# Modulated mLSTM/HGRN mixer layer with top-four routed expert feed-forward

A Trainium2 kernel in Tile, and a series of changes to it. Each change is traced through the code, then its result is given.

The kernel runs one layer on 256 tokens: mixer heads and an output projection into `x1`, then a router that picks four of 32 experts per token. Each expert visit gathers up to 64 token slots from the three BF parts in `hb` with one-hot matmuls, scales them into `xg`, starts the gate and up PSUM banks with bias matmuls from `bgu` in `biases`, and adds the weight products in `products`. `gated`, `act_steps`, `down` and `scatter` then form the activation and add the weighted result into `acc`; `more_slots` serves an expert's remaining tokens. Expert weights arrive by DMAs issued from SP into `chunk` tiles, and for the first expert partly into `scr` and `xr`. Tile orders all engines from the reads and writes it sees; `hmh`, `xr` and `scr` are reused through slices at fixed columns.

## The inputs

The reference program's inputs, by name, type and shape:

~~~text
x: float32 [1, 256, 1024]
c: float32 [1, 1024]
ctx: float32 [1, 256, 1024]
c_ctx: float32 [1024]
w_ada: float32 [1, 1024, 6144]
b_ada: float32 [1, 6144]
norm_mix_pre: float32 [1, 1024]
norm_mix_post: float32 [1, 1024]
norm_ffn_pre: float32 [1, 1024]
norm_ffn_post: float32 [1, 1024]
w_in: float32 [1, 1024, 6672]
b_in: float32 [1, 6672]
conv_w: float32 [1, 3, 3, 1024]
lb_raw: float32 [2, 2, 512]
m_norm: float32 [1, 512]
h_norm: float32 [1, 512]
w_pa: float32 [1, 512, 1024]
w_pb: float32 [1, 512, 1024]
w_out: float32 [1, 1024, 1024]
w_router: float32 [1, 1024, 32]
b_router: float32 [1, 32]
w_gu: float32 [1, 32, 1024, 2048]
b_gu: float32 [1, 32, 2048]
w_dn: float32 [1, 32, 1024, 1024]
b_dn: float32 [1, 32, 1024]
~~~

## The kernel

This version passes the check below. Parts that the changes do not touch are left out, as marked.

~~~python
from contextlib import ExitStack
import concourse.bass as bass
import concourse.tile as tile
from concourse import mybir
from concourse._compat import with_exitstack
F32 = mybir.dt.float32
F32R = mybir.dt.float32r
BF = mybir.dt.bfloat16
I32 = mybir.dt.int32
U32 = mybir.dt.uint32
AF = mybir.ActivationFunctionType
OP = mybir.AluOpType
AX = mybir.AxisListType
PSUM = bass.MemoryType.PSUM
P = 128
D = 1024
KB = 8
T = 256
NTOK = 512
HM = 4
E = 32
CAP = 64
EPS = 1e-6
BIG = 30000.0
NEG = -1e30
LEVELS = (64, 32, 16, 8, 4, 2, 1)
NTERM = 11
MQ, MK, MV, MO = 0, 512, 1024, 1536
HQ, HI, HG, HF = 2048, 2560, 3072, 3584
GA, GB, MG = 4608, 5632, 6656
C_ID, C_TRI, C_IOT, C_ROW, C_CM = 0, 128, 256, 320, 352
C_LM = C_CM + 256
NCONST = C_LM + NTERM * 32
# ... lines 34 to 54 left out
def layer_kernel(ctx: ExitStack, tc, x, ctxt, w_ada, b_ada, n_mix_post, n_ffn_post, w_in, b_in, w_pa, w_pb, w_out,
# ... lines 56 to 61 left out
    def show(name, ap):
        if dbg is not None and name in dbg:
            nc.gpsimd.dma_start(dbg[name], ap)
    def pool(name, space=None, stack=ctx):
        kw = {} if space is None else {"space": space}
        return stack.enter_context(tc.tile_pool(name=name, bufs=1, reuse_waits="tile", **kw))
    def bcast_rows(vec, n):
        return bass.AP(tensor=vec.tensor, offset=vec.offset, ap=[[0, P], [1, n]])
    cp = pool("cp")
    keep = pool("keep")
    ident = cp.tile([P, P], F32, name="ident")
    tri = cp.tile([P, P], BF, name="tri")
    onb = cp.tile([P, P], BF, name="onb")
    idb = cp.tile([P, P], BF, name="idb")
    iot = cp.tile([P, CAP], F32, name="iot")
    ecol = cp.tile([P, E], F32, name="ecol")
    wr_sb = cp.tile([P, KB, E], F32, name="wr_sb")
    s2c = cp.tile([P, KB], F32, name="s2c")
    a2c = cp.tile([P, KB], F32, name="a2c")
    br_sb = cp.tile([P, E], F32, name="br_sb")
    eps = cp.tile([P, 1], F32, name="eps")
    bgu = cp.tile([P, 512], F32, name="bgu")
    yss = cp.tile([P, 16], F32, name="yss")
    nwt = [cp.tile([P, w], F32, name=f"nwt{i}") for i, w in enumerate((2,) * 2 + (1,) * 8 + (16,) * 2 + (2,) * 4)]
    one1 = cp.tile([P, 1], F32, name="one1")
# ... lines 87 to 89 left out
    B_ADA, N_PRE, B_IN, N_FFN = 0, 48, 56, 108
    CONV, LB, MN, HN, COND = 0, 72, 88, 92, 96
    g2n = keep.tile([P, D], F32, name="g2n")
    xr = keep.tile([P, 4 * D], F32, name="xr")
    x1, h2 = (xr[:, i * 2 * D:(i + 1) * 2 * D].rearrange("p (c d) -> p c d", c=2) for i in range(2))
    hmh = keep.tile([P, 4 * 512], F32, name="hmh")
# ... lines 96 to 99 left out
    psm = pst.enter_context(tc.tile_pool(name="psm", bufs=1, space=PSUM, side="right", reuse_waits="tile"))
# ... lines 101 to 103 left out
    ada_sb = ctx.enter_context(tc.tile_pool(name="fa", bufs=1, side="right", reuse_waits="tile")).tile(
        [P, 2, 512], F32, name="ada_sb")
    rpool = lambda name, stack: stack.enter_context(tc.tile_pool(name=name, bufs=1, side="right", reuse_waits="tile"))
    fxh = rpool("fxh", ctx)
    fx, ringr, ring0, ring1, fs = (rpool(n, front) for n in ("fx", "ringr", "ring0", "ring1", "fs"))
    cols = fs.tile([P, 116], F32, name="cols")
    cols2 = fs.tile([P, 112], F32, name="cols2")
    xl = fx.tile([P, KB, NTOK], F32R, name="xl")
    xh = fxh.tile([P, KB, NTOK], F32R, name="xh", tag="c8")
    fps = ExitStack()
    fp = pool("fp", stack=fps)
    qT = fp.tile([P, HM, T], F32, name="qT")
    kT = fp.tile([P, HM, NTOK], F32, name="kT")
    img = [fp.tile([P, 6, 66], F32, name=f"img{i}") for i in range(2)]
    img += [a.rearrange("p (r w) -> p r w", w=66) for a in (g2n[:, 0:396], xr[:, 14 * T:14 * T + 396])]
    cim = [fp.tile([P, 258], F32, name="cim"), g2n[:, 400:658]]
    msk = fp.tile([P, NCONST - C_CM], F32, name="msk")
    cmask = msk[:, 0:256].rearrange("p (d t) -> p d t", d=2)
    lmask = msk[:, 256:].rearrange("p (n t) -> p n t", t=32)
    mgb = fp.tile([P, 2], F32, name="mgb")
    wmg = fp.tile([P, KB, 16], F32, name="wmg")
    bvi = fp.tile([P, 2, 512], F32, name="bvi")
    shc = fp.tile([P, 2, KB], F32, name="shc")
    scc = fp.tile([P, 2, KB], F32, name="scc")
    lb = fp.tile([P, 8], F32, name="lb")
    olb = fp.tile([P, 8], F32, name="olb")
    nb = fp.tile([P, 8], F32, name="nb")
    ss = fp.tile([P, 4], F32, name="ss")
    cs = fp.tile([P, KB, 32], F32, name="cs")
    csig = fp.tile([P, 16], F32, name="csig")
    msum = fp.tile([P, 4, 2], F32, name="msum")
    def raw_tile():
        return ringr.tile([P, 2048], F32, name="w", tag="w", bufs=2)
    hg1 = ExitStack()
    hg2 = ExitStack()
    hqT = hg2.enter_context(tc.tile_pool(name="hqs", bufs=1, side="right", reuse_waits="tile")).tile([P, HM, T], F32, name="hqT")
    st = ExitStack()
    sp = pool("sp", stack=st)
    rows = sp.tile([P, 3 * P + 2], F32, name="rows")
# ... lines 143 to 145 left out
    def ada_cols(i):
        t = sp.tile([P, KB, 512], F32, name="aw", tag="aw", bufs=2)
        for h in range(2):
            nc.sync.dma_start(t[:, :, 256 * h:256 * h + 256], w_ada[:, D * h + 256 * i:D * h + 256 * i + 256]
                              .rearrange("(k p) f -> p k f", p=P))
        return t
# ... lines 152 to 159 left out
    for t_ in img + cim:
        nc.gpsimd.memset(t_, 0.0)
    def ada_load(c0, k):
        w = raw_tile()
        nc.sync.dma_start(w, w_ada[k * P:(k + 1) * P, c0:c0 + 2048])
        return w
    def ada_mm(bank, w, k):
        for j in range(4):
            nc.tensor.matmul(bank[32 * j:32 * j + 32, :], cs[:, k, :], w[:, 512 * j:512 * j + 512],
                             start=(k == 0), stop=(k == KB - 1), skip_group_check=True)
    banks = []
    def mm_bank():
        banks.append("mm" if len(banks) % 3 < 2 or ada_runs else "am")
        return pmm.tile([P, 512], F32, name="mm", tag=banks[-1], bufs=2 if banks[-1] == "mm" else 1)
    def half(w_, k0, nk, c0, n):
        def load(w=None):
            w = raw_tile() if w is None else w
            nc.sync.dma_start(w.rearrange("p (k f) -> p k f", f=n),
                              w_[k0 * P:(k0 + nk) * P, c0:c0 + n].rearrange("(k p) f -> p k f", p=P))
            return w
        return load
    n_split = [0]
    ada_runs = []
    def split_tiles():
        n_split[0] += 1
        return [(ring0, ring1)[n_split[0] % 2].tile([P, 2048], F32R, name="wp", tag=t) for t in ("wh", "wl")]
    def split(w, eng):
        hi, lo = split_tiles()
        with after(last_xs):
            nc.scalar.copy(hi, w)
        with after([] if eng is nc.gpsimd else mods[-1:]):
            eng.tensor_tensor(lo, w, hi.bitcast(F32), op=OP.subtract)
        return hi, lo
    def mm3(o, ls, rs, late):
        n = len(ls)
        for i, (a, b) in enumerate(((0, 0), (0, 1), (1, 0)) if late == 0 else ((0, 0), (1, 0), (0, 1))):
            for k in range(n):
                nc.tensor.matmul(o, ls[k][a], rs[k][b], start=(i + k == 0), stop=(i == 2 and k == n - 1))
    def columns():
        tcol = psm.tile([P, 2, 116], F32, name="tcol", tag="tr", bufs=1)
# ... lines 200 to 210 left out
    def bounds():
        nc.vector.tensor_sub(lb, cols2[:, LB:LB + 8], cols2[:, LB + 8:LB + 16])
        nc.scalar.activation(olb, lb, AF.Sigmoid, scale=-1.0)
        nc.scalar.activation(lb, lb, AF.Sigmoid)
# ... lines 215 to 220 left out
        def finish():
            nc.vector.tensor_mul(t, dst, dst)
            nc.vector.tensor_mul(t, t, a)
            nc.vector.scalar_tensor_tensor(dst, t, 1.5, dst, op0=OP.add, op1=OP.mult)
            return ex
        return finish
    def rstd_of(dst, src, n):
        return rstd_begin(dst, src, n)()
# ... lines 229 to 231 left out
    def after(instructions):
        stack = ExitStack()
        for i_ in () if in_order else instructions:
            stack.enter_context(tc.issue_after(i_.ins))
        return stack
    def exp_table(instructions):
        with after(instructions):
            ld = nc.scalar.preload_act_table_set("natural_log_exp_and_others")
        return after([ld])
    def squares(toks, r, junk, i):
        sqs.append(nc.scalar.activation(junk, toks[:, i], AF.Square, accum_out=ss[:, 2 * r + i:2 * r + i + 1]))
    def normalised(toks, r):
        sl = ss[:, 2 * r:2 * r + 2]
        with after(sqs[-2:]):
            ex = rstd_of(sl, sl, D)
        for i in range(2):
            nc.vector.tensor_scalar(toks[:, i], toks[:, i], sl[:, i:i + 1], None, op0=OP.mult)
        return ex
    def tokens_T(toks, chunks=(0, 1)):
        for i in chunks:
            for g in range(2):
                tp = psm.tile([P, 4, P], F32, name="tp", tag="A", bufs=2)
# ... lines 254 to 260 left out
    def modulate(r, ks=range(KB)):
        sl = slice(r * T, (r + 1) * T)
        pairs = [ks[g:g + 2] for g in range(0, len(ks), 2)]
        def low(ks):
            for k in ks:
                mods.append(nc.vector.tensor_sub(xl[:, k, sl], xs[:, k], xh[:, k, sl].bitcast(F32)))
# ... lines 267 to 274 left out
        low(pairs[-1])
    def win(c0):
        return half(w_in, 0, KB, c0, 256)
    NF = 3
    fw = []
    def load_w(i):
        hl_ = split_tiles() if i < 2 else [sp.tile([P, 2048], F32R, name=n) for n in ("w2h", "w2l")]
        fw.append([a.rearrange("p (k f) -> p k f", k=KB) for a in [win((HQ, HQ + 256, MQ)[i])(None if i < 2 else sp.tile([P, 2048], F32, name="w2"))] + hl_])
    def first_w(u, i):
        w, hi, lo = (a[:, 2 * i:2 * i + 2] for a in fw[u])
        nc.scalar.copy(hi, w)
        nc.gpsimd.tensor_tensor(lo, w, hi.bitcast(F32), op=OP.subtract)
    def ada_a(i):
        bank = psm.tile([P, 512], F32, name="ada", tag="O", bufs=1)
# ... lines 289 to 293 left out
    def ada_b(i, between=lambda: None):
        mt = psm.tile([P, 4, P], F32, name="mt", tag="tr", bufs=1)
# ... lines 296 to 319 left out
    w3p = sp.tile([P, 2, 2048], F32R, name="w3p", tag="aw", bufs=2)
# ... lines 321 to 382 left out
                def blk(j=j, ev=ev):
                    b = mm_bank()
                    cs_ = slice(j * P, (j + 1) * P)
                    mm3(b[:, 0:n], [(h3[:, k, cs_], l3[:, k, cs_]) for k in range(KB)],
                        [(xh[:, k, 0:n], xl[:, k, 0:n]) for k in range(KB)], late)
                    ev(b)
# ... lines 389 to 403 left out
    def ev_hq(j):
        def ev(b):
            nc.scalar.activation(hqT[:, j], b[:, 0:T], AF.Identity, bias=bi(HQ + j * P))
        return ev
    def silu_hq():
        for j in range(2):
            q2 = hqT[:, 2 * j:2 * j + 2]
            sg = hq_.tile([P, 2, T], F32, name="sg", tag="sg", bufs=1)
            with after(last_xs):
                sig.append(nc.scalar.activation(sg, q2, AF.Sigmoid))
            nc.gpsimd.tensor_tensor(q2, q2, sg, op=OP.mult)
    def ev_hf(r):
        def ev(b):
            if r % 4 < 2:
                sig.append(nc.scalar.activation(lf[r], b, AF.Sigmoid, bias=bi(HF + r * P)))
                sig.append(nc.scalar.activation(kk[r], b, AF.Sigmoid, bias=nb[:, r:r + 1], scale=-1.0))
            else:
                nc.scalar.activation(lf[r], b, AF.Identity, bias=bi(HF + r * P))
        return ev
    def ev_hi(cc):
        def ev(b, i):
            nc.vector.tensor_add(hi_sb[:, 2 * i:2 * i + 2, cc * 256:(cc + 1) * 256], b.rearrange("p (c f) -> p c f", c=2),
                                 bvi[:, 1:2, cc * 256:(cc + 1) * 256].to_broadcast([P, 2, 256]))
        return ev
    def log_f(r):
        nc.scalar.activation(lf[r], lf[r], AF.Ln, scale=olb[:, r:r + 1], bias=lb[:, r:r + 1])
        nc.vector.tensor_scalar(kk[r], kk[r], olb[:, r:r + 1], None, op0=OP.mult)
# ... lines 431 to 440 left out
    def hgrn_head(h):
        q = hqT[:, h]
        rl = (h, 4 + h)
        A = hq_.tile([P, 2, T], F32, name="A", tag="A_", bufs=1)
        nc.vector.tensor_tensor_scan(A[:, 0], scm[0], lf[rl[0]][:, 0:T], 0.0, OP.mult, OP.add)
        nc.vector.tensor_tensor_scan(A[:, 1, ::-1], scm[1][:, ::-1], lf[rl[1]][:, 0:T][:, ::-1], 0.0, OP.mult, OP.add)
        G = hq_.tile([P, 2, T], F32, name="G", tag="G_", bufs=1)
# ... lines 448 to 455 left out
        X = xr[:, 0:14 * T].rearrange("p (d l t) -> p d l t", d=2, t=T)
        Y = hq_.tile([P, 2, 4, P], F32, name="Y", tag="Y", bufs=1)
        q2 = q.rearrange("p (c t) -> p c t", c=2)
        ks = hq_.tile([P, T], F32, name="ks", tag="ks", bufs=1)
# ... lines 460 to 492 left out
        tr = psm.tile([P, 2, 2, P], F32, name="trh", tag="tr", bufs=1)
# ... lines 494 to 496 left out
        kt = hq_.tile([P, 2, 2, P], F32, name="kt", tag="kt", bufs=1)
# ... lines 498 to 500 left out
        so = psm.tile([P, 2, P], F32, name="so", tag="O", bufs=1)
# ... lines 502 to 504 left out
        s0 = hq_.tile([P, 2, P], F32, name="s0", tag="s0", bufs=1)
# ... lines 506 to 519 left out
        pt = hq_.tile([P, 4, P], F32, name="pt", tag="pt", bufs=1)
        nc.scalar.activation(pt, pts, AF.Identity)
        for ch in range(2):
            db = psm.tile([P, NTERM, 32], F32, name="db", tag="A", bufs=2)
# ... lines 524 to 531 left out
            dm = hq_.tile([P, NTERM, 32], F32, name="dm", tag="dm", bufs=1)
            nc.vector.tensor_mul(dm, db, lmask)
            ds_ = hq_.tile([P, 32], F32, name="ds_", tag="ds_", bufs=2)
# ... lines 535 to 539 left out
        for ch in range(2):
            o = psm.tile([P, P], F32, name="ho_", tag="O", bufs=1)
# ... lines 542 to 575 left out
    M = {}
    def mlstm_pool():
# ... lines 578 to 581 left out
        for n in ("gi", "gf", "ga", "gb"):
            M[n] = mp.tile([R36, NTOK], F32, name=n + "_", tag=n + "_")
        M["gcol"] = mp.tile([P, 8, R36], F32, name="gcol")
    def gates():
# ... lines 586 to 589 left out
        wz = mp.tile([P, KB, P], F32R, name="wz", tag="wt0")
        wzl = mp.tile([P, KB, P], F32R, name="wzl", tag="wt1")
# ... lines 592 to 624 left out
        tg = psm.tile([P, 8, R36], F32, name="tg", tag="tr", bufs=1)
# ... lines 626 to 630 left out
    def silu_qk():
        while convs:
            convs.pop(0)()
        sg = hq_.tile([P, 2, NTOK], F32, name="csg", tag="Y")
# ... lines 635 to 645 left out
        def ev(b, i):
            bv = bvi[:, 0:1, cc * 256:(cc + 1) * 256].rearrange("p o (h d) -> p o h d", d=P)
            for c2 in range(2):
                nc.vector.tensor_add(v_sb[:, 2 * i + c2, 2 * cc:2 * cc + 2, 0:P],
                                     b[:, c2 * 256:(c2 + 1) * 256].rearrange("p (h d) -> p h d", d=P), bv[:, 0])
        return ev
    def g_col(d, kind, is_ctx, ch, h):
        if d == 0:
            i = ch if is_ctx else 2 + ch
        else:
            i = 2 + ch if is_ctx else ch
        return M["gcol"][:, 4 * kind + i, 32 * d + h:32 * d + h + 1]
    def mlstm_head(h):
        mp = M["mp"]
        sA = psm.tile([P, 2, T], F32, name="sA", tag="A", bufs=2)
        sB = psm.tile([P, 2, T], F32, name="sB", tag="tr", bufs=1)
# ... lines 662 to 666 left out
        nx = mp.tile([P, 2, 3, P], F32, name="nx", tag="nx", bufs=1)
# ... lines 668 to 672 left out
        W = []
        for d in range(2):
            wt = mp.tile([P, 7, P], F32, name="wt", tag=f"wt{d}", bufs=1)
# ... lines 676 to 691 left out
        for tch in range(2):
            o = psm.tile([P, 2, P + 1], F32, name="mo_", tag="O", bufs=1)
# ... lines 694 to 702 left out
            den = mp.tile([P, 2], F32, name="den", tag="den", bufs=2)
            dn2 = mp.tile([P, 2], F32, name="dn2", tag="dn2", bufs=2)
# ... lines 705 to 714 left out
    L = {}
    def late_pool():
        hg2.close()
        L["stack"] = ExitStack()
        lp = L["pool"] = L["stack"].enter_context(tc.tile_pool(name="late", bufs=1, side="right", reuse_waits="tile"))
        M["nm"] = rpool("nmp", M["stack"]).tile([P, 2, HM, T], F32, name="nm")
        L["aT"] = lp.tile([P, 2, 2, HM, T], F32R, name="aT")
        L["moh"] = lp.tile([P, 2, HM, T], F32, name="gmoh")
        L["mo"], L["hg"] = L["moh"][:, 0], L["moh"][:, 1]
        L["ga"], L["gb"] = (xr[:, i * 2 * D:(i + 1) * 2 * D].rearrange("p (k t) -> p k t", t=T) for i in range(2))
        L["g1n"] = lp.tile([P, D], F32, name="g1n")
        L["hj"] = ada_sb[:, 0]
    def ada_rest():
# ... lines 728 to 730 left out
        for hf in range(2):
            b = pmm.tile([P, 512], F32, name="am", tag="am", bufs=1)
# ... lines 733 to 738 left out
    def router_columns():
        t = psm.tile([P, 4, P], F32, name="s2t", tag="tr", bufs=1)
# ... lines 741 to 746 left out
        b = psm.tile([P, E], F32, name="sbp", tag="tr", bufs=1)
# ... lines 748 to 751 left out
    def ada_rows():
# ... lines 753 to 756 left out
        for i, dst, vec in ((0, L["g1n"], n_mix_post[0]), (3, g2n, n_ffn_post[0])):
            nc.sync.dma_start(dst, bass.AP(tensor=dr.tensor, offset=dr.offset + 1024 * i, ap=[[0, P], [1, D]]))
            nrm = M["mp"].tile([P, D], F32, name="nrm", tag="wt1")
            nc.sync.dma_start(nrm, bcast_rows(vec, D))
            nc.vector.tensor_mul(dst, dst, nrm)
    def ev_gate(n, c0, blk):
        def ev(b):
            nc.scalar.activation(L[n][:, blk], b[:, 0:T], AF.Identity, bias=bi(c0 + blk * P))
        return ev
    units = []
    def unit(load, run, before=None, after_=None):
        units.append((load, run, before, after_))
# ... lines 769 to 773 left out
    def to_hgrn():
        silu_hq()
        silu_qk()
        estack.append(exp_table(sig))
        for r in (0, 4, 1, 5):
            log_f(r)
    def first_heads():
        work.extend(hgrn_head(h) for h in (0, 1))
    def to_last():
        step(100)
        last_heads()
    def to_mlstm():
        step(100)
        mlstm_pool()
        work.append(gates())
        step(2)
# ... lines 790 to 797 left out
    def to_late():
        to_mlstm()
        late_pool()
        step(100)
        work.extend(mlstm_head(h) for h in range(HM))
        ada_rows()
    def head_norms():
# ... lines 805 to 823 left out
        for i, (src, gate, nrm) in enumerate(((h_m, gmo, MN), (h_h, ghg, HN))):
            for h in range(HM):
                tr = psm.tile([P, 2, P], F32, name="tra", tag="A", bufs=2)
# ... lines 827 to 843 left out
    def prep(u):
        w = u[0]()
        return split(w, nc.gpsimd if n_split[0] in on_pool else nc.vector)
    def small_loads():
# ... lines 848 to 851 left out
        tmp = hq_.tile([P, 352], F32, name="tmp", tag="Y")
# ... lines 853 to 873 left out
    v_sb = pool("vp", stack=vps).tile([P, 4, HM, P + 1], F32, name="v_sb")
    hp = pool("hp", stack=hg1)
    lfs = [hp.tile([P, 4, NTOK], F32, name=f"lf{i}") for i in range(2)]
    kks = hp.tile([P, 4, NTOK], F32, name="kks")
    lf = [lfs[(r % 4) // 2][:, 2 * (r // 4) + r % 2] for r in range(8)]
    kk = [kks[:, 2 * (r // 4) + r % 2] for r in range(8)]
    hq_ = hg2.enter_context(tc.tile_pool(name="hq_", bufs=1, side="right", reuse_waits="tile"))
    nc.gpsimd.memset(v_sb[:, :, :, P:P + 1], 1.0)
    hi_sb = hq_.tile([P, 4, 512], F32, name="hi_sb")
    scm = [hq_.tile([P, T], F32, name=f"scm{d}") for d in range(2)]
    cons1 = hq_.tile([P, T], F32, name="cons1")
# ... lines 885 to 889 left out
    pts = px.tile([P, 4, P], F32, name="pts", tag="xp")
# ... lines 891 to 893 left out
    NR = 9
    order = [0, 1, 2, 8, 6, 5, 4, 7, 3]
    n_chunk = [0]
    NE = 4
    turn = [(e + E // 2) % E for e in range(E)]
    HV = 12
    HD = 3
    EH = turn[HV]
    def chunk(dtype=F32):
        n_chunk[0] += 1
        i = order[(n_chunk[0] - 1) % len(order)]
        return (wr1 if i < 3 else wr2 if i < 8 else fxh).tile([P, 4096], dtype, name="wc", tag=f"c{i}")
    def rows_of(w, e, r0, n):
        a = w[e, r0:r0 + n * P, :] if type(e) is int else w[bass.ds(e, 1), r0:r0 + n * P, :].rearrange("o r f -> (o r) f")
        return a.rearrange("(k p) f -> p k f", p=P)
    def load_gu(e, i, fill=True):
        t = chunk().rearrange("p (k f) -> p k f", k=2)
        part = lambda j, n=1: nc.sync.dma_start(t[:, j:j + n], rows_of(w_gu, e, (2 * i + j) * P, n))
        if fill:
            part(0, 2)
        return t if fill else (t, part)
    def load_dn(e, i, n=4):
        t = chunk().rearrange("p (k f) -> p k f", k=4)
        for j in range(0, 4, n):
            nc.sync.dma_start(t[:, j:j + n], rows_of(w_dn, e, (4 * i + j) * P, n))
        return t
# ... lines 920 to 922 left out
    def first_gu(i, j):
        if len(gu_first) <= i:
            first_loads[i] = load_gu(turn[0], i, False)
            gu_first.append(first_loads[i][0])
        first_loads[i][1](j)
    def first_merge(i):
        mraw[i] = merges[i]()
# ... lines 930 to 940 left out
    for i, u in enumerate(units[1:], 1):
# ... lines 942 to 945 left out
        for j, blk in enumerate(u[1](*cur)):
# ... lines 947 to 953 left out
            for f, *args in load_at.get((i, j), ()):
                if not gu_first:
# ... lines 956 to 961 left out
                    hb0, hb2 = (rl.tile([P, 2, D], BF, name=n) for n in ("hb0", "hb2"))
# ... lines 963 to 979 left out
    wo = [None] * 4
    def split_out(q_, hl_, eng, w):
        nc.scalar.copy(hl_[0], w)
        eng.tensor_tensor(hl_[1], w, hl_[0].bitcast(F32), op=OP.subtract)
        wo[q_] = [a.rearrange("p (k f) -> p k f", k=KB) for a in hl_]
    def low_part(blk):
        nc.vector.tensor_sub(yl[:, blk], gga[:, blk], yh[:, blk].bitcast(F32))
    t, load_part = load_gu(turn[1], 0, False)
    gu_second = [t]
    def parts_of(blks):
        for blk in blks:
            nc.scalar.copy(yh[:, blk], gga[:, blk])
        for blk in blks:
            low_part(blk)
    def load_out(q_, t):
        nc.sync.dma_start(t.rearrange("p (k f) -> p k f", k=KB),
                          w_out[:, 256 * q_:256 * q_ + 256].rearrange("(k p) f -> p k f", p=P))
# ... lines 997 to 1043 left out
    def terms(ch, q_, part, ks):
# ... lines 1045 to 1048 left out
        for k in ks:
            nc.tensor.matmul(b[:, (q_ % 2) * 256:(q_ % 2) * 256 + 256], (yh, yl)[l][:, k, toks_[ch]], wo[q_][r][:, k],
                             start=(part == 0 and k == 0), stop=(part == 2 and k == KB - 1), skip_group_check=True)
    def leave(ch, hf, between=lambda: None):
        b = banks_[ch, hf]
        nc.scalar.activation(h2[:, ch, halves_[hf]], b, AF.Square, accum_out=ys2[:, ch, hf:hf + 1])
        end = between()
        nc.vector.tensor_mul(ybuf[:, ch, halves_[hf]], b, L["g1n"][:, halves_[hf]])
        return end
    def first_norm(ch):
        r1 = yss[:, ch:ch + 1]
        nc.vector.tensor_add(r1, ys2[:, ch, 0:1], ys2[:, ch, 1:2])
        return rstd_begin(r1, r1, D)
    def residual(ch, hf):
        hs_, r1 = halves_[hf], yss[:, ch:ch + 1]
        nc.vector.scalar_tensor_tensor(x1[:, ch, hs_], ybuf[:, ch, hs_], r1, x1[:, ch, hs_], op0=OP.mult, op1=OP.add)
    def second_norm(ch):
        r2 = yss[:, 2 + ch:3 + ch]
        nc.vector.tensor_add(r2, xs2[:, ch, 0:1], xs2[:, ch, 1:2])
        return rstd_begin(r2, r2, D)
    def squares(ch, hf):
        nc.scalar.activation(ybuf[:, ch, halves_[hf]], x1[:, ch, halves_[hf]], AF.Square, accum_out=xs2[:, ch, hf:hf + 1])
# ... lines 1071 to 1097 left out
    lg = rl.tile([P, 2, E], F32, name="lg")
    top = rl.tile([P, 2, 8], F32, name="top")
    idx = rl.tile([P, 2, 8], U32, name="idx")
    idf = rl.tile([P, 2, 8], F32, name="idf")
    mbf = rl.tile([P, 2, E], BF, name="mbf")
    R = rl.tile([P, 2, E], F32, name="R")
    cnt = rl.tile([P, E], I32, name="cnt")
    cmax = rl.tile([P, 1], I32, name="cmax")
# ... lines 1106 to 1110 left out
    def turned(ch, g):
        tr = psm.tile([P, 4, P], F32, name="trr", tag="A", bufs=2)
        for k in range(4):
            nc.tensor.transpose(tr[:, k], x1[:, ch, (4 * g + k) * P:(4 * g + k + 1) * P], ident)
        return tr
    def logits(ch):
        lT = psm.tile([P, P], F32, name="lT", tag="O", bufs=1)
        for g in range(2):
            for k in range(4):
                nc.tensor.matmul(lT[32 * k:32 * k + 32], wr_sb[:, 4 * g + k], xT[ch][g][:, k], start=(g == 0),
                                 stop=(g == 1), skip_group_check=True)
        return lT
    def logits_back(ch, lT):
        l_sb = trT[:, ch * P:(ch + 1) * P]
        nc.scalar.copy(l_sb, lT)
        lgs[ch] = psm.tile([P, 4, E], F32, name="lgs", tag="tr", bufs=1)
        nc.tensor.transpose(lgs[ch].rearrange("p k e -> p (k e)"), l_sb, ident)
    def select(ch):
        nc.vector.tensor_reduce(lsum[:, ch], lgs[ch].rearrange("p k e -> p e k"), AX.X, OP.add)
        nc.vector.scalar_tensor_tensor(lg[:, ch], lsum[:, ch], yss[:, 2 + ch:3 + ch], br_sb, op0=OP.mult, op1=OP.add)
        nc.vector.max(top[:, ch], lg[:, ch])
        nc.vector.max_index(idx[:, ch], top[:, ch], lg[:, ch])
        nc.vector.tensor_copy(idf[:, ch], idx[:, ch])
        nc.vector.tensor_tensor(eq[:, ch], ecol[:, None, :].to_broadcast([P, 4, E]),
                                idf[:, ch, 0:4, None].to_broadcast([P, 4, E]), op=OP.is_equal)
        with nc.allow_low_precision("sums of at most one 1"):
            nc.vector.tensor_reduce(mbf[:, ch], eq[:, ch].rearrange("p j e -> p e j"), AX.X, OP.add)
    def biases(e, n=CAP, sel=None):
        G = P // n
        W = D // G
        banks = [p_.tile([P, 512], F32, name=t, tag=t, bufs=1 + (t == "sc"))[:, 0:W]
                 for p_, t in (((pb, "pg"), (pb, "pu")) if n == CAP else ((pb, "dn"), (pm, "sc")))]
        sel = pk if sel is None else sel
        for u in range(2):
            for g in range(G):
                j, c0 = divmod(D * u + W * g, 512)
                nc.tensor.matmul(banks[u][n * g:n * g + n, :], sel[:, 4 * e + j:4 * e + j + 1].to_broadcast([P, n]),
                                 bgu[:, c0:c0 + W], start=True, stop=False, skip_group_check=True)
        return banks
    def token_slots(ch):
        nc.vector.tensor_scalar(big[:, ch], mbf[:, ch], -BIG, BIG, op0=OP.mult, op1=OP.add)
        nc.vector.tensor_add(R[:, ch], rk[:, ch], big[:, ch])
        nc.vector.tensor_scalar(oh0[:, ch], iot, R[:, ch, turn[0]:turn[0] + 1], None, op0=OP.is_equal)
    def part(i, ch, hf, eng=nc.scalar):
        d, h, x_, r2 = hb[i][:, ch, halves_[hf]], h2[:, ch, halves_[hf]], x1[:, ch, halves_[hf]], yss[:, 2 + ch:3 + ch]
        if i == 2:
            eng.tensor_tensor(d, h, hb1[:, ch, halves_[hf]], op=OP.subtract)
        elif i == 1:
            nc.scalar.copy(d, h)
        else:
            nc.scalar.activation(d, x_, AF.Identity, scale=r2)
    def rest(ch, hf, eng):
        h, x_, r2, h0 = h2[:, ch, halves_[hf]], x1[:, ch, halves_[hf]], yss[:, 2 + ch:3 + ch], hb0[:, ch, halves_[hf]]
        if eng is nc.vector:
            eng.scalar_tensor_tensor(h, x_, r2, h0, op0=OP.mult, op1=OP.subtract)
        else:
            eng.tensor_scalar(h, x_, r2, None, op0=OP.mult)
            eng.tensor_tensor(h, h, h0, op=OP.subtract)
    def first_tokens(ch):
        for i in range(3):
            for k in range(KB):
                nc.tensor.matmul(xp[:, k], hb[i][:, ch, k * P:(k + 1) * P], oh0[:, ch],
                                 start=(ch == 0 and i == 0 and k == 0), stop=(ch == 1 and i == 2), skip_group_check=True)
    def modulated(xg, xp):
        for k in range(KB):
            nc.scalar.activation(xg[:, k], xp[:, k], AF.Identity, scale=a2c[:, k:k + 1], bias=s2c[:, k:k + 1])
    t00, t01 = turned(0, 0), turned(0, 1)
    end2()
    end1 = leave(1, 1, lambda: first_norm(1))
    pmm_.close()
    pb = pool("pb", PSUM, moe)
# ... lines 1182 to 1195 left out
    end2 = second_norm(1)
    nc.scalar.copy(xT[1][1], t11)
    part(0, 0, 1)
    rest(0, 1, nc.gpsimd)
# ... lines 1200 to 1203 left out
    rk = psm.tile([P, 3, E], F32, name="rk", tag="O", bufs=1)
    xp = px.tile([P, KB, CAP], F32, name="xp", tag="xp")
    nc.tensor.matmul(rk[:, 0], tri, mbf[:, 0], start=True, stop=True)
    banks = biases(turn[0], sel=ident)
# ... lines 1208 to 1214 left out
    token_slots(0)
    nc.tensor.matmul(rk[:, 1], onb, mbf[:, 0], start=True, stop=False)
    nc.tensor.matmul(rk[:, 1], tri, mbf[:, 1], start=False, stop=True)
    first_tokens(0)
    rest(1, 0, nc.vector)
# ... lines 1220 to 1225 left out
    first_tokens(1)
    xg = hmh[:, 0:512].rearrange("p (k c) -> p k c", k=KB)
    modulated(xg, xp)
    for ch in range(2):
        nc.tensor.matmul(rk[:, 2], onb, mbf[:, ch], start=(ch == 0), stop=(ch == 1))
# ... lines 1231 to 1234 left out
    for i in range(3, 8):
        wr2.tile([P, 4096], F32, name="wc", tag=f"c{i}")
    rt = mo = rpool("rt", moe)
    scr = rt.tile([P, 1536], F32, name="scr")
    scr = [scr[:, i * 512:i * 512 + 512] for i in range(3)] + [hmh[:, 1536:2048]]
    tw = rt.tile([P, 2, 4], F32, name="tw")
    tsm = rt.tile([P, 2], F32, name="tsm")
    shape = [P, 2, 4, E]
    wsel = rl.tile([P, 2, E], F32, name="wsel")
    wT, bdn = scr[3][:, 0:256], scr[3][:, 256:512]
    cmf, nk, emf, mk, mk64 = (hmh[:, c:c + E] for c in (1728, 1760, 1216, 1248, 1280))
    t8, i8, mf, im = hmh[:, 1312:1320], hmh[:, 1320:1328].bitcast(U32), hmh[:, 1328:1330], hmh[:, 1332:1336]
    emi = rl.tile([P, E], I32, name="emi")
    Rv = rl.tile([P, 2, E + 1], F32, name="Rv")
    wv = rl.tile([P, 2, E + 1], F32, name="wv")
    pk = rl.tile([P, P], F32, name="pk")
    t2 = hmh[:, 1664:1728].rearrange("p (c e) -> p c e", c=2)
    early = slice(turn[0], turn[0] + HD)
    nc.vector.tensor_copy(cmf, big[:, 0])
    nc.vector.memset(cmf[:, early], 0.0)
    nc.vector.max(t8, cmf)
    nc.vector.max_index(i8, t8, cmf)
    nc.vector.tensor_copy(mf[:, 0:1], i8[:, 0:1])
    nc.vector.tensor_scalar(mk, ecol, mf[:, 0:1], None, op0=OP.is_equal)
    nc.vector.tensor_scalar(nk, mk, -1.0, 1.0, op0=OP.mult, op1=OP.add)
    nc.vector.tensor_mul(emf, ecol, nk)
# ... lines 1261 to 1263 left out
    def exchanged(dst, src):
        nc.vector.tensor_tensor(t2, src, mk[:, None, :].to_broadcast([P, 2, E]), op=OP.mult)
        nc.vector.tensor_reduce(mf, t2, AX.X, OP.add)
        nc.vector.tensor_tensor(t2, src, nk[:, None, :].to_broadcast([P, 2, E]), op=OP.mult)
        for ch in range(2):
            nc.vector.scalar_tensor_tensor(dst[:, ch, 0:E], mk, src[:, ch, EH:EH + 1], t2[:, ch], op0=OP.mult, op1=OP.add)
        nc.vector.tensor_copy(dst[:, :, EH], mf)
        nc.vector.tensor_scalar(dst[:, :, E], mf, -float(CAP) if dst is Rv else 0.0, None, op0=OP.add)
    exchanged(Rv, R)
    nc.vector.tensor_scalar(mk64, mk, float(CAP), float(CAP), op0=OP.mult, op1=OP.add)
    nc.vector.tensor_tensor(t2[:, 0], big[:, 0], mk64, op=OP.subtract)
    nc.vector.tensor_reduce(cmax, t2[:, 0], AX.X, OP.max)
    nc.vector.tensor_scalar(t2[:, 0], t2[:, 0], 0.0, None, op0=OP.max)
    nc.vector.tensor_copy(cnt, t2[:, 0])
    for ch in range(2):
        nc.vector.tensor_tensor(R[:, ch], R[:, ch], mk64, op=OP.subtract)
    id4, pk4 = (a.rearrange("p (e j) -> p e j", j=4) for a in (ident, pk))
    t4 = hmh[:, 1536:1536 + P].rearrange("p (e j) -> p e j", j=4)
    m4 = mk[:, :, None].to_broadcast([P, E, 4])
    nc.vector.tensor_tensor(t4, id4, m4, op=OP.mult)
    nc.vector.tensor_reduce(im, t4.rearrange("p e j -> p j e"), AX.X, OP.add)
    nc.vector.tensor_tensor(pk4, id4, nk[:, :, None].to_broadcast([P, E, 4]), op=OP.mult)
    nc.vector.tensor_tensor(t4, id4[:, EH:EH + 1].to_broadcast([P, E, 4]), m4, op=OP.mult)
    nc.vector.tensor_add(pk, pk, hmh[:, 1536:1536 + P])
    nc.vector.tensor_copy(pk4[:, EH], im)
# ... lines 1289 to 1293 left out
    for ch in range(2):
        nc.vector.tensor_scalar(tw[:, ch], tw[:, ch], tsm[:, ch:ch + 1], None, op0=OP.mult)
    nc.vector.tensor_tensor(eq, eq, tw[:, :, :, None].to_broadcast(shape), op=OP.mult)
    nc.vector.tensor_reduce(wsel, eq.rearrange("p c j e -> p c e j"), AX.X, OP.add)
    exchanged(wv, wsel)
    show("R", R.rearrange("p a b -> p (a b)"))
    show("wsel", wsel.rearrange("p a b -> p (a b)"))
    pst.close()
    pm = moe.enter_context(tc.tile_pool(name="pm", bufs=1, space=PSUM, side="right", reuse_waits="tile"))
    acc = h2
    hm4 = [hmh[:, i * 512:(i + 1) * 512] for i in range(4)]
    wT4 = wT.rearrange("p (c j e) -> p c j e", c=2, j=4)
    def weights_T():
        wtp = pm.tile([P, T], F32, name="wtp", tag="sc", bufs=2)
        for ch in range(2):
            nc.tensor.transpose(wtp[:, ch * P:(ch + 1) * P], wT4[:, ch].rearrange("p j e -> p (j e)"), ident)
        nc.vector.tensor_copy(wT, wtp)
    def bias_mm(q_, bank):
        b = bank.rearrange("p (c f) -> p c f", c=2)
        ps_ = slice(32 * q_, 32 * q_ + 32)
        for ch in range(2):
            nc.tensor.matmul(b[:, ch], wT[ps_, ch * P:(ch + 1) * P], bdn[ps_], start=True, stop=True)
        return b
    def sum_bias(q_, b):
        dst = acc[:, :, 256 * q_:256 * q_ + 256]
        nc.vector.tensor_add(dst, dst, b)
    def load_gus(e, last=False):
        gu = []
        while len(gu) < 4:
# ... lines 1323 to 1329 left out
        return gu
    def load_dns(e, last=False):
        return [load_dn(e, i, 1 if last and i else 4) for i in range(2)]
    def selection(col, n=CAP, R=Rv):
        oh = mo.tile([P, 2, n], BF, name="oh", tag="oh", bufs=2)
        for ch in range(2):
            nc.vector.tensor_scalar(oh[:, ch], iot[:, 0:n], R[:, ch, col:col + 1], None, op0=OP.is_equal)
        return oh
    def gather(oh, n=CAP, at=0):
        xp = px.tile([P, KB, n], F32, name="xp", tag="xp")
        for k in range(KB):
            i = 0
            for ch in range(2):
                for part in hb:
                    nc.tensor.matmul(xp[:, k], part[:, ch, k * P:(k + 1) * P], oh[:, ch], start=(i == 0), stop=(i == 5))
                    i += 1
        if n < CAP:
            xg = scr[3][:, 0:KB * n].rearrange("p (k c) -> p k c", k=KB)
        else:
            xg = hm4[at % 2].rearrange("p (k c) -> p k c", k=KB)
        modulated(xg, xp)
        return xg
    def slots(oh, n=CAP):
        op_ = pm.tile([P, T], BF, name="op_", tag="ot")
        for ch in range(2):
            for g in range(P // n):
                nc.tensor.transpose(op_[n * g:n * g + n, ch * P:(ch + 1) * P], oh[:, ch], idb)
        ohT = mo.tile([P, T], F32R, name="ohT", tag=f"ohT{n}", bufs=2 if n == CAP else 1)
        nc.vector.tensor_copy(ohT, op_)
        return ohT
    def products(banks, gu, xg, ks, n=CAP):
        G = P // n
        W = D // G
        for k in ks:
            rows_ = gu[k // 2][k % 2] if type(gu[k // 2]) is list else gu[k // 2][:, k % 2]
            for u in range(2):
                for g in range(G):
                    c0 = D * u + W * g
                    w_ = rows_[c0 // 512] if type(rows_) is list else rows_[:, c0:c0 + W]
                    nc.tensor.matmul(banks[u][n * g:n * g + n, :], xg[:, k], w_,
                                     start=False, stop=(k == KB - 1), skip_group_check=True)
    def gated(banks, n=CAP, last=False):
        W = D * n // P
        g, u, s = [a[:, 0:W] for a in scr[0:3]]
        cols_ = [slice(0, W)] if not last else [slice(0, W // 2), slice(W // 2, W)]
        for c_ in cols_:
            nc.vector.tensor_scalar(g[:, c_], banks[0][:, c_], 7.0, None, op0=OP.min)
            nc.scalar.activation(s[:, c_], g[:, c_], AF.Sigmoid, scale=1.702)
        for c_ in cols_:
            nc.vector.tensor_scalar(u[:, c_], banks[1][:, c_], 7.0, -7.0, op0=OP.min, op1=OP.max)
            nc.vector.scalar_tensor_tensor(u[:, c_], u[:, c_], 1.0, g[:, c_], op0=OP.add, op1=OP.mult)
            nc.vector.tensor_mul(u[:, c_], u[:, c_], s[:, c_])
        return u
    def act_steps(u, n=CAP, parts=2):
        G = P // n
        J = KB // G
        aT_ = hm4[2][:, 0:J * P].rearrange("p (j g c) -> p j g c", j=J, g=G)
        tp = pm.tile([P, J, G, n], F32, name="tpa", tag="tpa")
        for i in range(parts):
            js = range(i * J // parts, (i + 1) * J // parts)
            for j in js:
                nc.tensor.transpose(tp[:, j].rearrange("p g c -> p (g c)"), u[:, j * P:(j + 1) * P], ident)
            js = slice(js[0], js[-1] + 1)
            nc.scalar.activation(aT_[:, js], tp[:, js], AF.Identity)
            yield aT_
    def act_T(u, n=CAP):
        return next(act_steps(u, n, 1))
    ys = [mo.tile([P, 512], F32R, name=f"ys{i}") for i in range(2)]
    def two_parts(b):
        nc.scalar.copy(ys[0], b)
        nc.vector.tensor_sub(ys[1], b, ys[0].bitcast(F32))
    def down(dn, aT_, tag="dn"):
        b = pb.tile([P, 512], F32, name="dnl", tag=tag)
# ... lines 1403 to 1408 left out
    def scatter(col, ohT, ch, first=False):
        s = [pm.tile([P, 512], F32, name="sc", tag="sc", bufs=2) for hf in range(2)]
        for i in range(2):
            for hf in range(2):
                ps_ = slice(64 * hf, 64 * hf + 64)
                nc.tensor.matmul(s[hf], ohT[ps_, ch * P:(ch + 1) * P], ys[i][ps_], start=(i == 0), stop=(i == 1))
        for hf in range(2):
            dst = acc[:, ch, hf * 512:hf * 512 + 512]
# ... lines 1417 to 1420 left out
    def more_slots(e, gu, dn, first):
# ... lines 1422 to 1424 left out
        oh = selection(e, n, R)
        xg, ohT = gather(oh, n), slots(oh, n)
        banks = biases(e, n, ident)
        products(banks, gu, xg, range(KB), n)
        aT_ = act_T(gated(banks, n), n)
        for hf in range(2):
            b = pb.tile([P, 512], F32, name="dn", tag="dn")
            for j in range(2):
                for g in range(4):
                    i = 2 * g + j
                    nc.tensor.matmul(b[n * g:n * g + n, :], aT_[:, j, g], dn[i // 4][:, i % 4, hf * 512:hf * 512 + 512],
                                     start=(j == 0), stop=(j == 1), skip_group_check=True)
            two_parts(b)
            for ch in range(2):
                s = pm.tile([P, 512], F32, name="sc", tag="sc", bufs=2)
                for i in range(2):
                    nc.tensor.matmul(s, ohT[:, ch * P:(ch + 1) * P], ys[i], start=(i == 0), stop=(i == 1))
                dst = acc[:, ch, hf * 512:hf * 512 + 512]
                nc.vector.scalar_tensor_tensor(dst, s, wsel[:, ch, e:e + 1], dst, op0=OP.mult, op1=OP.add)
    def scatter_last(e, b, ohT, ys):
        estack.append(exp_table([nc.scalar.copy(ys[0], b)]))
        nc.vector.tensor_sub(ys[1], b, ys[0].bitcast(F32))
        for ch in range(2):
            for hf in range(2):
                ps_ = slice(64 * hf, 64 * hf + 64)
                p_, t = ((pm, "sc"), (pm, "sc"), (pb, "pu"), (pb, "dn"))[2 * ch + hf]
                s = p_.tile([P, 512], F32, name="sc", tag=t, bufs=1 + (t == "sc"))
                for i in range(2):
                    nc.tensor.matmul(s, ohT[ps_, ch * P:(ch + 1) * P], ys[i][ps_], start=(i == 0), stop=(i == 1))
                dst = acc[:, ch, hf * 512:hf * 512 + 512]
                nc.vector.scalar_tensor_tensor(dst, s, wv[:, ch, e:e + 1], dst, op0=OP.mult, op1=OP.add)
                nc.scalar.activation(s, dst, AF.Square, accum_out=yss[:, 2 * ch + hf:2 * ch + hf + 1])
                (nc.vector if ch == 1 and hf else nc.gpsimd).tensor_tensor(dst, dst, g2n[:, hf * 512:hf * 512 + 512], op=OP.mult)
    def count(src, engines=mybir.ALL_ENGINES):
        return nc.values_load(src, engines=engines, min_val=0, max_val=T + CAP)
    ohT = slots(oh0)
    gu_first.append([scr, xr[:, 2 * D:4 * D]])
    first_dn = []
    for what in ("second", "second", 0, "second", "down", 1, "down"):
        if what == "second":
            gu_second.append(load_gu(turn[1], len(gu_second)))
        elif what == "down":
            first_dn.append(load_dn(turn[0], len(first_dn)))
        else:
            rows_ = w_gu[turn[0], (6 + what) * P:(7 + what) * P, :]
            for i in range(1 if what else 4):
                nc.sync.dma_start(*((gu_first[3][1], rows_) if what else (scr[i], rows_[:, 512 * i:512 * i + 512])))
    loaded = [(gu_first, first_dn), (gu_second, load_dns(turn[1]))]
    visits = [(e, e) for e in turn]
    visits.insert(HV + 1, (EH, E))
    NV = len(visits)
    prev = None
    xgs, ohs, ohTs = {0: xg}, {}, {0: ohT}
    for n, (e, col) in enumerate(visits):
        final = n == NV - 1
# ... lines 1480 to 1485 left out
        if final:
            most = nc.values_load(cmax[0:1, 0:1], min_val=-2 * CAP, max_val=T)
            nc.gpsimd.tensor_copy(wT4, wsel.unsqueeze(2).to_broadcast([P, 2, 4, E]))
        if n == NE:
            for q_ in range(4):
                nc.gpsimd.dma_start(bdn[32 * q_:32 * q_ + 32], b_dn[:, 256 * q_:256 * q_ + 256])
        if prev:
# ... lines 1493 to 1495 left out
            if final:
                weights_T()
                for q_ in range(2):
                    sum_bias(q_, bias_mm(q_, pm.tile([P, 512], F32, name="b", tag="sc", bufs=2)))
# ... lines 1500 to 1516 left out
        if final:
            spare = [p_.tile([P, 512], F32, name="b", tag=t, bufs=1 + (t == "sc")) for p_, t in ((px, "xp"), (pb, "dn"))]
# ... lines 1519 to 1549 left out
_INS = ["x", "ctx", "w_ada", "b_ada", "norm_mix_post", "norm_ffn_post", "w_in", "b_in", "w_pa", "w_pb", "w_out", "w_router",
        "b_router", "w_gu", "b_gu", "w_dn", "b_dn"]
_OUTS = [((1, 256, 1024), "float32")]
# ... lines 1553 to 1566 left out
def kernel(**inputs):
# ... lines 1568 to 1574 left out
    for name, a in _arrays(inputs).items():
        arrays[f"in_{name}_dram"] = a
        args.append(nc.dram_tensor(f"in_{name}_dram", a.shape, _mybir.dt.from_np(a.dtype), kind="ExternalInput").ap())
    for i, (shape, dtype) in enumerate(_OUTS):
        dt = _mybir.dt.from_np(_np.dtype(dtype))
        args.append(nc.dram_tensor(f"out_{i}_dram", shape, dt, kind="ExternalOutput").ap())
# ... lines 1581 to 1585 left out
~~~

## The check

Each version is built for the chip and then run in the instruction-level simulator with its race detector on. The run must end, and the outputs must be finite and agree with the reference within bounds. A version can fail by a data race (a PSUM bank conflict among them), a semaphore race, a deadlock, NaN or inf, wrong values, a read of memory that it has not written, or a refusal by the build. The simulator fills memory that was never written with NaN and refuses most reads of bytes that still belong to an earlier tile. Tile gives a tile its slot at its first write; tiles of one tag take their slots in the order in which the code first writes them, while other ready work may be reordered; a deadlock over slots is found when the kernel is built.

## Change 1, to the kernel above

~~~diff
--- before.py
+++ after.py
@@ -1284,7 +1284,7 @@
     nc.vector.tensor_reduce(im, t4.rearrange("p e j -> p j e"), AX.X, OP.add)
     nc.vector.tensor_tensor(pk4, id4, nk[:, :, None].to_broadcast([P, E, 4]), op=OP.mult)
     nc.vector.tensor_tensor(t4, id4[:, EH:EH + 1].to_broadcast([P, E, 4]), m4, op=OP.mult)
-    nc.vector.tensor_add(pk, pk, hmh[:, 1536:1536 + P])
+    nc.vector.tensor_add(pk, pk.bitcast(F32), hmh[:, 1536:1536 + P])
     nc.vector.tensor_copy(pk4[:, EH], im)
     nc.vector.tensor_scalar(tsm, top[:, :, 0], -1.0, None, op0=OP.mult)
     for ch in range(2):
@@ -1296,6 +1296,9 @@
     nc.vector.tensor_tensor(eq, eq, tw[:, :, :, None].to_broadcast(shape), op=OP.mult)
     nc.vector.tensor_reduce(wsel, eq.rearrange("p c j e -> p c e j"), AX.X, OP.add)
     exchanged(wv, wsel)
+    bhi, blo = hmh[:, 1536:2048].bitcast(F32R), bgu.bitcast(F32R)
+    nc.scalar.copy(bhi, bgu)
+    nc.vector.tensor_sub(blo, bgu, bhi.bitcast(F32))
     show("R", R.rearrange("p a b -> p (a b)"))
     show("wsel", wsel.rearrange("p a b -> p (a b)"))
     pst.close()
~~~

The change splits `bgu` into a rounded part `bhi` in `hmh[:, 1536:2048]` and a remainder `blo` written over `bgu`, and views `pk` as F32 in one add. Two things are to be checked: whether `bgu` holds, at every later call of `biases`, the values that its matmuls need, and whether `hmh[:, 1536:2048]` holds nothing still to be read when `bhi` is written.

`bgu` is one [P, 512] tile. With `n` = 64, `W` is 512, so each matmul in `biases` takes all 512 columns as its moving operand, lets column `4 * e + j` of the selection pick the partition, and starts the bank onto which `products` adds with `start=False`. `banks = biases(turn[0], sel=ident)` stands before the split and reads the full bias.

Then `nc.scalar.copy(bhi, bgu)` takes the rounded part, and `nc.vector.tensor_sub(blo, bgu, bhi.bitcast(F32))` stores only the difference in the bytes of `bgu`. The diff leaves `biases` alone: its operand is still `bgu` and never `bhi`. Every later call, with `pk` or with `ident` in `more_slots`, starts its banks from a rounding remainder.

Columns 1536:2048 of `hmh` carry `t4`, `t2`, `cmf` and `nk`. `exchanged(wv, wsel)`, the last printed reader of `t2` and `nk`, precedes the copy; `wT`, `bdn` and the DMA into `scr[3]` are written after it. That place holds, and `pk.bitcast(F32)` views an F32 tile as F32. The lost expert bias makes the outputs wrong.

Verdict: it gives wrong values.

Result: the version gave wrong values.

~~~text
output 0 (1, 256, 1024): relative error 1.374e-01 (under 2e-2 is asked for); farthest at (0, 169, 340): 2.419003486633301 for 0.026485726237297058
~~~

## Change 2, to the kernel above

~~~diff
--- before.py
+++ after.py
@@ -1235,8 +1235,8 @@
     for i in range(3, 8):
         wr2.tile([P, 4096], F32, name="wc", tag=f"c{i}")
     rt = mo = rpool("rt", moe)
-    scr = rt.tile([P, 1536], F32, name="scr")
-    scr = [scr[:, i * 512:i * 512 + 512] for i in range(3)] + [hmh[:, 1536:2048]]
+    scr = rt.tile([P, 1024], F32, name="scr")
+    scr = [scr[:, 0:512], scr[:, 512:1024], bgu, hmh[:, 1536:2048]]
     tw = rt.tile([P, 2, 4], F32, name="tw")
     tsm = rt.tile([P, 2], F32, name="tsm")
     shape = [P, 2, 4, E]
~~~

The change shortens the `scr` tile to 1024 columns and lets `bgu` serve as the third of its four buffers. Two things are to be checked: whether `bgu` still holds the bias at every call of `biases` that reads it, and whether the four pieces of the `w_gu` row block loaded into `scr` stay intact until `products` has read them.

`biases` reads `bgu[:, c0:c0 + W]`, all 512 columns for `n` = 64, and partitions `4 * e` to `4 * e + 3` are an expert's bias. `banks = biases(turn[0], sel=ident)` is printed before `scr` exists, and Tile keeps its reads ahead of later writes. At `what` = 0 the DMA loop then fills `scr[i]` for `i` 0 to 3; `i` = 2 puts columns 1024:1536 of a 128-row block of `w_gu` over the whole of `bgu`. `gated` next takes `s` from `scr[2]`, so its Sigmoid activation overwrites the same 512 columns again. Any call of `biases` after the DMA, through `pk` or from `more_slots`, starts its banks from weights or sigmoid values.

The four pieces are read by `products` at `k` = 6 as `rows_[c0 // 512]`, with `c0` 0, 512, 1024 and 1536. `gated` for that visit needs the banks that `products` finishes at `k` = 7, so its writes follow those reads. `bdn`, in `scr[3]`, is loaded only at `n == NE`, visit 4. The pieces stay intact; the bias does not, and the later experts' values are wrong.

Verdict: it gives wrong values.

Result: the version gave wrong values.

~~~text
output 0 (1, 256, 1024): relative error 3.813e-01 (under 2e-2 is asked for); farthest at (0, 21, 256): 1.0045417547225952 for 9.009743690490723
~~~

## Change 3, to the kernel above

~~~diff
--- before.py
+++ after.py
@@ -1151,16 +1151,18 @@
         nc.vector.tensor_scalar(big[:, ch], mbf[:, ch], -BIG, BIG, op0=OP.mult, op1=OP.add)
         nc.vector.tensor_add(R[:, ch], rk[:, ch], big[:, ch])
         nc.vector.tensor_scalar(oh0[:, ch], iot, R[:, ch, turn[0]:turn[0] + 1], None, op0=OP.is_equal)
+    paired = lambda a, ch, hf: a[:, ch, halves_[hf]].rearrange("p (q j) -> p j q", j=4)
+    blocks4 = lambda a, ch, hf: a[:, ch, halves_[hf]].rearrange("p (j q) -> p j q", j=4)
     def part(i, ch, hf, eng=nc.scalar):
-        d, h, x_, r2 = hb[i][:, ch, halves_[hf]], h2[:, ch, halves_[hf]], x1[:, ch, halves_[hf]], yss[:, 2 + ch:3 + ch]
+        d, h, x_, r2 = blocks4(hb[i], ch, hf), paired(h2, ch, hf), paired(x1, ch, hf), yss[:, 2 + ch:3 + ch]
         if i == 2:
-            eng.tensor_tensor(d, h, hb1[:, ch, halves_[hf]], op=OP.subtract)
+            eng.tensor_tensor(d, h, blocks4(hb1, ch, hf), op=OP.subtract)
         elif i == 1:
             nc.scalar.copy(d, h)
         else:
             nc.scalar.activation(d, x_, AF.Identity, scale=r2)
     def rest(ch, hf, eng):
-        h, x_, r2, h0 = h2[:, ch, halves_[hf]], x1[:, ch, halves_[hf]], yss[:, 2 + ch:3 + ch], hb0[:, ch, halves_[hf]]
+        h, x_, r2, h0 = paired(h2, ch, hf), paired(x1, ch, hf), yss[:, 2 + ch:3 + ch], blocks4(hb0, ch, hf)
         if eng is nc.vector:
             eng.scalar_tensor_tensor(h, x_, r2, h0, op0=OP.mult, op1=OP.subtract)
         else:
@@ -1223,6 +1225,9 @@
     part(1, 1, 1)
     token_slots(1)
     part(2, 1, 1, nc.vector)
+    oh1 = hmh[:, 1088:1152].bitcast(BF).rearrange("p (c s) -> p c s", c=2)
+    for ch in range(2):
+        nc.vector.tensor_scalar(oh1[:, ch], iot, R[:, ch, turn[1]:turn[1] + 1], None, op0=OP.is_equal)
     first_tokens(1)
     xg = hmh[:, 0:512].rearrange("p (k c) -> p k c", k=KB)
     modulated(xg, xp)
~~~

The change stores each half of the `hb` tiles with its columns regrouped by index modulo four, and computes a selection `oh1` for `turn[1]` in `hmh[:, 1088:1152]`. Two things are to be checked: whether the feature order in `xg` matches the `w_gu` rows and the `a2c` and `s2c` columns, and whether `hmh[:, 1088:1152]` holds nothing still needed when `oh1` is written.

`paired` views a half of 512 columns as `"p (q j) -> p j q"` with `j` = 4, and `blocks4` views the destination as four blocks of 128. `part` therefore puts feature 512·hf + 4q + j at column 512·hf + 128·j + q of each `hb` tile. `first_tokens` and `gather` slice `k * P:(k + 1) * P`, so partition q of `xp[:, k]`, with k = 4·hf + j, carries feature 512·hf + 4q + j.

`rows_of` still rearranges `"(k p) f -> p k f"`, so partition q of weight block k is `w_gu` row 128·k + q; the added lines leave `a2c` and `s2c` in that pairing too. The indices agree only where 3q = 127j, at j = 0, q = 0 and j = 3, q = 127: two of 512 features per half. `products` multiplies all others by the wrong row.

`oh1` takes 64 F32 columns, 128 BF values, after both `token_slots` calls have written `R`. The printed slices of `hmh` near it are 0:512 for `xg` and 1216 upward for the routing scratch; `hm4[2]` covers 1088:1152 only later, in `act_steps`. No printed line conflicts there, but every expert computes from scrambled features.

Verdict: it gives wrong values.

Result: the version gave wrong values.

~~~text
output 0 (1, 256, 1024): relative error 9.883e-01 (under 2e-2 is asked for); farthest at (0, 122, 256): -7.740529537200928 for 8.364937782287598
~~~
